# A change to a kernel

A Trainium2 kernel in raw Bass. Each change is traced through the code before it is run; then its result is given, and at the end why.

## The inputs

From the reference program:

~~~python
D_MODEL = 1024
BATCH = 1
SEQ = 256
DEPTH = 2
GRID_W = 64
CTX_LEN = 256
HEAD_DIM = 64
A_HEADS = 8
A_KV_HEADS = 2
A_GROUP = A_HEADS // A_KV_HEADS
B_HEADS = 4
C_GROUPS = 4
C_GROUP_DIM = 64
C_WIDTH = C_GROUPS * C_GROUP_DIM
POOL_WINDOWS = (2, 4, 8, 16)
NA_WIN_ROWS = 8
NA_WIN_COLS = 16
Q_BLOCK = 128
ROPE_THETA = 10000.0
AXIS_ROPE_DIM = HEAD_DIM // 2
N_BRANCHES = 3
D_FF = 2816
N_EXPERTS = 8
TOP_K = 2
D_FF_EXPERT = 3584
N_DENSE_LAYERS = (DEPTH + 1) // 2
N_MOE_LAYERS = DEPTH // 2
EPS = 1e-6
A_Q = A_HEADS * HEAD_DIM
A_KV = A_KV_HEADS * HEAD_DIM
B_W = B_HEADS * HEAD_DIM
IN_SPLITS = (A_Q, A_KV, A_KV, B_W, B_W, B_W, C_WIDTH, N_BRANCHES * D_MODEL)
IN_COLS = sum(IN_SPLITS)
kernel_name = "hybrid_parallel_gqa_natten_pool_moe_diffusion"
_drawn_inputs = setup_inputs
def setup_inputs(seed: int = 0) -> dict:
    key = jax.random.key(seed)
    ks = jax.random.split(key, 32)
    f32 = jnp.float32
    D = D_MODEL
    def nrm(k, shape, scale):
        return jax.random.normal(k, shape, f32) * scale
    return {
        "x": nrm(ks[0], (BATCH, SEQ, D), 1.0),
        "c": nrm(ks[1], (BATCH, D), 1.0),
        "ctx": nrm(ks[2], (BATCH, CTX_LEN, D), 1.0),
        "c_ctx": nrm(ks[3], (D,), 1.0),
        "w_mod": nrm(ks[4], (DEPTH, D, 6 * D), 0.5 * D ** -0.5),
        "b_mod": nrm(ks[5], (DEPTH, 6 * D), 0.02),
        "norm1_g": 1.0 + nrm(ks[6], (DEPTH, D), 0.02),
        "norm2_g": 1.0 + nrm(ks[7], (DEPTH, D), 0.02),
        "w_in": nrm(ks[8], (DEPTH, D, IN_COLS), D ** -0.5),
        "q_norm_g": 1.0 + nrm(ks[9], (DEPTH, HEAD_DIM), 0.02),
        "k_norm_g": 1.0 + nrm(ks[10], (DEPTH, HEAD_DIM), 0.02),
        "na_rel_bias": nrm(ks[11], (DEPTH, B_HEADS, 2 * NA_WIN_ROWS - 1, 2 * NA_WIN_COLS - 1), 0.5),
        "pool_w": nrm(ks[12], (DEPTH, C_GROUPS, C_GROUP_DIM, C_GROUP_DIM), C_GROUP_DIM ** -0.5),
        "pool_scale": 1.0 + nrm(ks[13], (DEPTH, C_WIDTH), 0.1),
        "w_branch_a": nrm(ks[14], (DEPTH, A_Q, D), A_Q ** -0.5),
        "w_branch_b": nrm(ks[15], (DEPTH, B_W, D), B_W ** -0.5),
        "w_branch_c": nrm(ks[16], (DEPTH, C_WIDTH, D), C_WIDTH ** -0.5),
        "w_out": nrm(ks[17], (DEPTH, D, D), D ** -0.5),
        "ffn_w1": nrm(ks[18], (N_DENSE_LAYERS, D, D_FF), D ** -0.5),
        "ffn_w3": nrm(ks[19], (N_DENSE_LAYERS, D, D_FF), D ** -0.5),
        "ffn_w2": nrm(ks[20], (N_DENSE_LAYERS, D_FF, D), D_FF ** -0.5),
        "router_w": nrm(ks[21], (N_MOE_LAYERS, D, N_EXPERTS), D ** -0.5),
        "router_b": nrm(ks[22], (N_MOE_LAYERS, N_EXPERTS), 0.01),
        "moe_w1": nrm(ks[23], (N_MOE_LAYERS, N_EXPERTS, D, D_FF_EXPERT), D ** -0.5),
        "moe_w3": nrm(ks[24], (N_MOE_LAYERS, N_EXPERTS, D, D_FF_EXPERT), D ** -0.5),
        "moe_w2": nrm(ks[25], (N_MOE_LAYERS, N_EXPERTS, D_FF_EXPERT, D), D_FF_EXPERT ** -0.5),
        "final_g": 1.0 + nrm(ks[26], (D,), 0.02),
    }
def setup_inputs(seed=0):
    import zlib
    import numpy as np
    out = dict(_drawn_inputs(seed))
    spreads = {}
    factors = {'norm1_g': 7.039,
     'norm2_g': 3.814,
     'q_norm_g': 8.0,
     'k_norm_g': 8.0,
     'na_rel_bias': 5.724,
     'router_b': 4.63,
     'final_g': 2.79}
    for name, (base, spread) in spreads.items():
        noise = np.random.default_rng([zlib.crc32(name.encode()), seed]).standard_normal(out[name].shape)
        drawn = base * np.exp(spread * noise) if base else spread * noise
        out[name] = __import__('jax').numpy.asarray(drawn.astype(out[name].dtype))
    for name, factor in factors.items():
        out[name] = (out[name] * factor).astype(out[name].dtype)
    return out
~~~

## The kernel

This version passes the check below. Parts that the changes do not touch are left out, as marked.

~~~python
from contextlib import ExitStack
import numpy as np
import concourse.bass as bass
from concourse import mybir
F32 = mybir.dt.float32
F32R = mybir.dt.float32r
I32 = mybir.dt.int32
ALU = mybir.AluOpType
ACT = mybir.ActivationFunctionType
AX = mybir.AxisListType.X
P = 128
D = 1024
DC = D // P
S = 256
T = 2 * S
CTX, LAT = 0, 1
DEPTH = 2
HD = 64
GRID_W = 64
# ... lines 20 to 23 left out
N_EXPERTS = 8
F_EXPERT = 3584
GROUPS = F_EXPERT // 512
SLOTS = 96
PASSES = -(-S // SLOTS)
# ... lines 29 to 35 stand in the diff
_at = 0
for _name, _n in (("ident", P), ("ones", P), ("eps", 1), ("fold", 8), ("perm", P), ("before", P), ("blk2", 32), ("cos", S),
                  ("sin", S), ("wmask", GRID_W), ("iota", PASSES * SLOTS), ("lower", 64), ("pick", 8), ("rank_at", 8),
                  ("spare", 8)):
# ... lines 40 to 52 left out
N_VEC = _at
# ... lines 54 to 193 left out
SLABS, FILLS = schedule()
# ... lines 195 to 225 left out
for _g in range(GROUPS):
    EXPERT_SLABS += [("up", _g, _i) for _i in range(4)]
    if _g:
        EXPERT_SLABS += [("down", _g - 1, _i) for _i in range(2)]
# ... lines 230 to 237 stand in the diff
    STREAM += [("up", _n, _i) for _i in range(4)]
    if _n:
        STREAM += [("down", _n - 1, _i) for _i in range(2)]
STREAM += [("down", STEPS - 1, _i) for _i in range(2)]
STREAM_AT = {k: n for n, k in enumerate(STREAM)}
assert len(STREAM) == N_EXPERTS * N_EXPERT_SLABS
SCATTER_AT, GATHER_AT = 2, 5
PHASES = DC // 2
HALF_PHASES = PHASES // 2
RANK_AT = (0, 5, 1, 2, 6, 3, 4, 7)
# ... lines 248 to 262 stand in the diff
        def at(name, kb, shape, dt=F32):
            return nc.alloc_sbuf_tensor_at(name, shape, dt, offset=base + -(-int(kb * 1024) // 32) * 32)
        def sem(name):
            return ctx.enter_context(nc.semaphore(name))
        def psum(name, shape):
            return ctx.enter_context(nc.psum_tensor(name, shape, F32))
        ring = [at(f"slab{i}", 8 * i, [P, DC, 256]) for i in range(RING)]
        w_hi = [at(f"w_hi{i}", kb, [P, DC, 256], F32R) for i, kb in enumerate((24, 32, 64, 148, 168))]
# ... lines 271 to 295 left out
        PR = at("PR", 164, [P, 2, 2, T])
        PT = at("PT", 172, [P, 4, 4, S])
        QK_SQ = at("QK_SQ", 164, [P, 4, T])
        Q_SUMS = at("Q_SUMS", 172, [P, T])
        K_TOK = at("K_TOK", 184, [P, KEY_TILES, P])
        K_TOK_SQ = at("K_TOK_SQ", 186, [P, KEY_TILES, P])
        SQ_SUM, SQ = ({k: at(f"{n}{k[0]}{k[1]}", kb_ if k in ((0, 2), (1, 1)) else kb, [P, T])
                       for k in ((0, 1), (0, 2), (1, 1), (1, 2))}
                      for n, kb, kb_ in (("SQ_SUM", 176, 96), ("SQ", 180, 98)))
        TMP = at("TMP", 184, [P, 2, T])
        DT = at("DT", 164, [P, 2, T])
        H_FIRST = at("H_FIRST", 168, [P, 4, T])
        H_NEW = at("H_NEW", 88, [P, 4, T])
        PW = at("PW", 188, [P, 2, P])
        LOGITS = at("LOGITS", 184, [P, S])
        COND_ROW = at("COND_ROW", 164, [P, 2, D])
        row_slab = [at(f"row_slab{i}", kb, [P, 2, D]) for i, kb in enumerate((172, 180, 148))]
        CONST = at("CONST", 189, [P, N_CONST])
        VEC = at("VEC", 195, [P, N_VEC])
        kb = 195 + N_VEC * 4 / 1024
        small = {}
        for name, n in (("cond", 34 * DC), ("modrow", 512), ("mod0", 96), ("mod1", 96), ("scale1", 2 * DC), ("scale2", 2 * DC),
                        ("rms", 4), ("rrms", 4), ("qks", 32), ("qkr", 32), ("k_sums", 8), ("k_rms", 8), ("k_rrms", 8),
                        ("gq8", 1), ("router", 32 * DC), ("router_bias", N_EXPERTS),
                        ("sqrt", 1), ("mx", 48), ("nm", 48), ("rs", 48), ("ri", 48), ("t1", S)):
            kb = -(-kb * 1024 // 32) * 32 / 1024
# ... lines 322 to 346 stand in the diff
        W, POS = (at(n, 150 + i / 8, [P, 2, N_EXPERTS + 1]) for i, n in enumerate(("W", "POS")))
        PERM, MIXED = at("PERM", 185, [P, 8, 8]), at("MIXED", 185.25, [P, 2, 8, 8])
        KEY, PLACED, ORDERF, COUNT_AT = (at(n, 186 + i / 16, [P, 8]) for i, n in enumerate(
            ("KEY", "PLACED", "ORDERF", "COUNT_AT")))
        ORDER = at("ORDER", 186.25, [P, 8], I32)
        W_AT, POS_AT, POS_OVER = (at(n, 186.5 + i / 8, [P, 2, N_EXPERTS + 1]) for i, n in enumerate(
# ... lines 353 to 369 left out
        def mod_vec(layer, part, chunk, stream):
            col = (part * DC + chunk) * 2 + (1 - stream)
# ... lines 372 to 381 left out
        slab_in = [sem(f"slab_in{i}") for i in range(RING)]
# ... lines 383 to 426 left out
        moe_in = [sem(f"moe_in{i}") for i in range(MOE_RING)]
        onehot_ready, gathered, he_ready = sem("onehot_ready"), sem("gathered"), sem("he_ready")
        weighted_ready, he_dve_ready = sem("weighted_ready"), sem("he_dve_ready")
        last_turn, htok_act, htok_dve = sem("last_turn"), sem("htok_act"), sem("htok_dve")
# ... lines 431 to 442 left out
        def wait_full(eng, key):
            n = FILLS[key]
            eng.wait_ge(full[n % BANKS], n // BANKS + 1)
        def wait_taken(eng, key):
            n = FILLS[key]
            eng.wait_ge(free[n % BANKS], n // BANKS + 1)
        def wait_mod(eng, i):
            if i % 2:
                wait_full(eng, ("mod", i // 2))
            else:
                eng.wait_ge(first_pair_made, i // 2 + 1)
        def freed(key):
            return free[FILLS[key] % BANKS]
        def wait_parts(eng, key):
            eng.wait_ge(lo_pool, SPLITS[key] + 1)
            if key in SHARED:
                eng.wait_ge(lo_dve, SHARED.index(key) + 1)
        def low_part(eng, engine, key, lo_col, hi_col, done):
            n, at = SPLITS[key], SLABS[key]
            eng.wait_ge(hi_ready, n + 1)
            eng.wait_ge(slab_in[at % RING], 16 * (at // RING + 1))
            raw, hi, lo = (t[:].rearrange("p k n -> p (k n)")[:, lo_col:hi_col]
                           for t in (ring[at % RING], w_hi[SPLIT_PLACE[key]], w_lo[SPLIT_PLACE[key]]))
            engine.tensor_tensor(lo, raw, hi.bitcast(F32), ALU.subtract).then_inc(done, 1)
# ... lines 467 to 472 left out
        def wait_first_h_low(eng, c):
            if c in LOW_BY_DVE:
                eng.wait_ge(h_lo_dve[0, 1], LOW_BY_DVE.index(c) + 1)
            else:
                eng.wait_ge(h_lo_ready, LOW_BY_POOL.index(c) + 1)
        def wait_h_low(eng, key, c, s):
            eng.wait_ge(h_lo_dve[key], DC * s + c + 1)
# ... lines 480 to 485 left out
            return 2 * (j * tiles + first) + g
        def streams_of(layer):
            return (CTX, LAT) if layer == 0 else (LAT,)
# ... lines 489 to 495 stand in the diff
            eng.wait_ge(slab_used, i * N_EXPERT_SLABS + k + 1)
        up = [bank[0], bank[1]]
        down = [bank[2], bank[3]]
# ... lines 499 to 502 left out
        pair_gath = gath + [turned[1], wt_bank]
        first_gath = gath + down
        LAST_CHUNKS = (6, 7)
        def most_tokens(eng):
            eng.wait_ge(counts_ready, 2)
            return eng.value_load(MAXI[0:1, 0:1], min_val=0, max_val=S + SLOTS)
        def overflow_steps(eng, most, body, skip, final):
            with eng.If(most > SLOTS):
                eng.wait_ge(out_done, 16 * DC // 2)
                with eng.Fori(0, N_EXPERTS) as e:
                    count = eng.value_load(COUNT[0:1, bass.ds(e, 1)], min_val=0, max_val=S + SLOTS)
                    for again in range(1, PASSES):
                        i = e * (PASSES - 1) + (N_EXPERTS + again - 1)
                        with eng.If(count > SLOTS * again):
                            body(e, i, again)
                            eng.wait_ge(x_added, i * 4 + 4)
                            eng.sem_inc(step_over, 1)
                        with eng.Else():
                            skip()
                final(1)
        block = ctx.enter_context(nc.Block())
        @block.sync
        def _(sp):
# ... lines 526 to 539 left out
            def load_slab(n, key):
                if n >= RING:
                    before = order[n - RING]
                    if is_split(before):
                        wait_parts(sp, before)
                    else:
                        wait_mod(sp, before[1] // 2)
                dst = ring[n % RING].rearrange("p k n -> p (k n)")[:, 0:slab_size(key)]
                sp.dma_start(dst, slab_source(key)).then_inc(slab_in[n % RING], 16)
# ... lines 549 to 553 left out
            def side_load(i):
                n = OUT_OF_RING.index(i)
                if n < 2:
                    wait_full(sp, ("in", 0, ("u", 1)))
                else:
                    wait_mod(sp, OUT_OF_RING[n - 2])
# ... lines 560 to 564 left out
            def row_loads(n):
                if n == 4:
                    wait_full(sp, ("w3", 0, 0, 1, LAT))
                    sp.dma_start(COND_ROW[:].rearrange("p a n -> p (a n)"), a["cond_row"]).then_inc(cond_row_in, 16)
                for _ in range(ROW_LOADS.get(n, 0)):
                    r = next(row_at)
                    if r >= 3:
                        sp.wait_ge(rows_made, row_sums(r - 2))
                    sp.dma_start(row_slab[r % 3][:].rearrange("p a n -> p (a n)"), a["w_mod_rows"][r])\
                        .then_inc(row_in[r % 3], 16)
            sp.dma_start(VEC[:], a["vecs"]).then_inc(vecs_in, 16)
            start_mod(0)
            sp.dma_start(XT[:].rearrange("p k n -> p (k n)"), a["xt"]).then_inc(x_in, 16)
            sp.dma_start(CONST[:, 0:N_FIRST_CONST], a["consts"][:, 0:N_FIRST_CONST]).then_inc(consts_in, 16)
# ... lines 579 to 583 left out
            for n in range(2, len(order)):
# ... lines 585 to 587 left out
                if order[n] == ("in", 1, W_IN_BV):
                    wait_full(sp, last_fill(("in", 1, W_IN_BK)))
                    sp.dma_start(POOL[:].rearrange("p a g n -> p (a g n)"), a["pool_mat"]).then_inc(pool_in[1], 16)
                    sp.dma_start(BIAS[:].rearrange("p a h n -> p (a h n)"), a["rel_bias"][1]).then_inc(bias_in[1], 16)
# ... lines 592 to 600 left out
                        side_load(i + 1)
            def expert_load(k, e):
                kind, g, i = EXPERT_SLABS[k]
                if kind == "up":
# ... lines 605 to 618 stand in the diff
                return sp.value_load(ORDER[0:1, p:p + 1], min_val=0, max_val=N_EXPERTS - 1)
            expert_of = {}
            def stream_load(k):
                kind, n, i = STREAM[k]
                p, g = divmod(n, GROUPS)
                src, each = (a["moe_up"], 4) if kind == "up" else (a["moe_w2"], 2)
                row = (each * g + i) * P
                if p:
                    if p not in expert_of:
                        expert_of[p] = expert_at(p)
                    rows = src[bass.ds(expert_of[p] * (GROUPS * each * P) + row, P), :]
                else:
                    rows = src[row:row + P, :]
                sp.dma_start(moe_slab[k % MOE_RING][:].rearrange("p k n -> p (k n)"), rows)\
                    .then_inc(moe_in[k % MOE_RING], 16)
            wait_taken(sp, ("proj", 1, 3, 2, 1))
            for k in range(5):
                stream_load(k)
            for k in range(RING):
                wait_parts(sp, ("out", 1, 4 - RING + k))
                stream_load(5 + k)
            wait_full(sp, ("out", 1, 3, 1))
            for k in range(5 + RING, MOE_RING):
                stream_load(k)
            for k in range(MOE_RING, len(STREAM)):
                sp.wait_ge(slab_used, k - MOE_RING + 1)
                stream_load(k)
            def overflow(e, i, again):
# ... lines 647 to 649 left out
            def final(again):
                for c in (0, 6, 2, 4):
                    if c in LAST_CHUNKS:
                        sp.wait_ge(out_pool, 2 * again + 2)
                    else:
                        sp.wait_ge(out_ready, 6 * again + c + 2)
                    sp.dma_start(a["out"][:, S * c:S * (c + 2)], OUT[:, c:c + 2, :].rearrange("p k n -> p (k n)"))\
                        .then_inc(out_done, 16)
                if again:
# ... lines 659 to 665 stand in the diff
            lo_of = iter(SPLITS)
            def next_low_part():
                key = next(lo_of)
                if key in (("in", 0, 0), ("in", 0, 1)):
# ... lines 670 to 672 left out
            def h_low_parts(chunks):
                for c in chunks:
                    pool.wait_ge(h_hi_ready[0, 1], c + 1)
                    nc.gpsimd.tensor_tensor(H_LO[:, c, :], H_FIRST[:, c % 4, :], H_HI[:, c, :].bitcast(F32),
                                            ALU.subtract).then_inc(h_lo_ready, 1)
# ... lines 678 to 711 left out
            def final(again):
# ... lines 713 to 716 left out
            most = most_tokens(pool)
# ... lines 718 to 720 left out
        def _(pe):
# ... lines 722 to 728 left out
            def slab(key):
# ... lines 730 to 733 left out
                pe.wait_ge(slab_in[n % RING], 16 * (n // RING + 1))
# ... lines 735 to 776 left out
            def turned_mod(g):
                out = fill(("turned_mod", g))
                wait_taken(pe, ("mod", g))
                for m in range(2):
                    row = 256 * (g % 2) + P * m
# ... lines 782 to 988 left out
            def attention(layer):
                pairs, steps = attention_pairs(layer), attention_steps(layer)
                c_lat = lat_col(layer)
                def scores(n):
# ... lines 993 to 1004 left out
                    half = [slice(HD * g, HD * g + HD) for g in range(2)]
# ... lines 1006 to 1017 left out
                def turn(n):
                    stream = pairs[steps[n][0]][2]
                    for g in range(2):
# ... lines 1021 to 1023 left out
                        for t in range(4):
                            if stream == LAT:
                                src = P * t
                            else:
                                kt, qt = divmod(t, 2)
                                src = S * qt + P * kt
                            ins = nc.tensor.transpose(turned[g][:, P * t:P * t + P], PR[:, n % 2, g, src:src + P], ident)
                        ins.then_inc(turned_full[layer], 1)
                def values(p, n):
                    branch, j, stream = pairs[p]
                    cols = place(branch, j)[2]
# ... lines 1035 to 1193 left out
            def route():
# ... lines 1195 to 1218 left out
                for i in range(4):
                    half, t = divmod(i, 2)
# ... lines 1221 to 1232 left out
                mm(out[:, 8:24].rearrange("p (r e) -> p r e", r=2), ones,
                   SEL[:, 0, :].unsqueeze(1).to_broadcast([P, 2, N_EXPERTS]), start=False, stop=False,
                   skip_group_check=True)
                filled(mm(out[:, 16:24], ones, SEL[:, 1, :], start=False, stop=True, skip_group_check=True),
                       ("prefix",))
            def gather_phase(j, out, experts=2):
                n = experts * SLOTS
                for c in range(2):
# ... lines 1241 to 1247 stand in the diff
            def turn_weights(made):
                pe.wait_ge(weighted_ready, made)
                for t in range(2):
                    ins = nc.tensor.transpose(wt_bank[0:SLOTS, P * t:P * t + P], WEIGHTED[:, t, :], ident)
                ins.then_inc(weights_turned, 1)
            def token_groups(outs, rows, w, first, last):
                for t in range(len(rows)):
# ... lines 1255 to 1276 left out
            def wait_gathered(rows, j):
                pe.wait_ge((he_ready, he_dve_ready)[j % 2], rows + j // 2 + 1)
            def up_slab(i, w, he, rows, groups=3):
                for kk in range(2):
                    k = 2 * i + kk
                    if rows is not None and kk == 0:
                        wait_gathered(rows, i)
# ... lines 1284 to 1286 left out
            def down_slab(n, i, w, made, groups=3):
                g = n % GROUPS
                pe.wait_ge(ge_ready, made)
                for kk in range(2):
                    k = 2 * i + kk
                    first, last = g == 0 and k == 0, g == GROUPS - 1 and k == 3
                    rows = [GE[:, n % 2, t, 32 * k:32 * k + 32] for t in range(groups)]
# ... lines 1294 to 1301 left out
            def scatter_quarter(n, out, slots=SLOTS):
                for c in range(2):
                    col = P * (2 * n + c)
# ... lines 1305 to 1309 left out
            def stream():
                def slab_of(key):
                    k = STREAM_AT[key]
                    wait_stream_slab(pe, k)
                    return moe_slab[k % MOE_RING]
                def scatter(e, n):
                    pe.wait_ge(scatter_ready, e + 1)
                    wait_tokens_out(e, n, groups_at(e))
                    if n == 3 and e < N_EXPERTS - 1:
                        pe.wait_ge(x_added, 4 * e + 1)
                    scatter_quarter(n, last_gath[n] if e == N_EXPERTS - 1 else scatter_banks[n], SLOTS_AT[e])
# ... lines 1321 to 1327 stand in the diff
                        up_slab(i, slab_of(("up", n, i)), PLACE_AT[e], rows, groups_at(e))
                    if gather:
                        if e:
                            pe.wait_ge(x_added, 4 * e)
                        pe.wait_ge(onehot_ready, gather + 1)
                        for j in range(PHASES):
# ... lines 1334 to 1352 left out
                for n in range(4):
                    if n == 3:
                        beside(up[0], 1)
                    scatter(N_EXPERTS - 1, n)
            def expert(e, i, again):
                pe.wait_ge(onehot_ready, i + 1 - GATHERED_BEFORE)
                for j in range(PHASES):
                    if j >= 2:
                        wait_gathered(HALF_PHASES * (i - GATHERED_BEFORE), j - 2)
                    gather_phase(j, gath[j % 2], 1)
                turn_weights(i + 1)
# ... lines 1364 to 1370 stand in the diff
                        pe.wait_ge(gt_ready, i * GROUPS + g)
                    for half in range(2):
                        up_slab(half, slab_of(("up", g, half)), 0, rows)
                    for half in range(2, 4):
                        up_slab(half, slab_of(("up", g, half)), 0, rows)
                    if g:
                        for half in range(2):
                            down_slab(g - 1, half, slab_of(("down", g - 1, half)), i * GROUPS + g)
# ... lines 1379 to 1405 left out
            for j in range(PHASES):
                if j % 2 == 0:
                    pe.wait_ge(htok_act, j + 2)
                    pe.wait_ge(htok_dve, j + 2)
# ... lines 1410 to 1413 left out
            def skip():
                for s, n in ((gathered, PHASES), (weights_turned, 1), (slab_used, N_EXPERT_SLABS), (scattered, 4)):
                    pe.sem_inc(s, n)
            def final(again):
# ... lines 1418 to 1422 left out
            most = most_tokens(pe)
            overflow_steps(pe, most, expert, skip, final)
        @block.scalar
        def _(act):
            af = nc.scalar.activation
            hi_of = iter(SPLITS)
            def high_part():
                key = next(hi_of)
                act.wait_ge(slab_in[SLABS[key] % RING], 16 * (SLABS[key] // RING + 1))
# ... lines 1432 to 1446 left out
            def squares(key, lo, hi, chunks, src_ready):
                if chunks[0] == 0 and key != (0, 1):
                    af(small["sqrt"][:], eps, ACT.Sqrt)
                for c in chunks:
# ... lines 1451 to 1453 left out
                    af((sq_bank[c % 2] if 0 < c < DC - (key != (0, 1)) else SQ[key])[:, 0:hi - lo], XT[:, c, lo:hi], ACT.Square).then_inc(sq_ready[key], 1)
# ... lines 1455 to 1600 left out
            def attention(layer):
                pairs, steps = attention_pairs(layer), attention_steps(layer)
                def exps(n):
# ... lines 1604 to 1608 left out
                    for g in range(2):
                        key = ("score", layer, n, g)
                        for qt in (t,) if stream == LAT else range(2):
                            lo, hi = (0, T) if stream == LAT else (S * qt, S * qt + S)
                            col = 4 * p + 2 * qt + g
# ... lines 1614 to 1618 left out
                def turned_copy(n):
                    p, t = steps[n]
                    for g in range(2):
# ... lines 1622 to 1624 left out
                        if pairs[p][2] == LAT:
                            dst = PT[:, (2 * p + g) % 4, :, P * t:P * t + P]
                            src = turned[g][:].rearrange("p (t n) -> p t n", t=4)
                        else:
                            dst = PT[:, (2 * p + g) % 4, 0:2, :]
                            src = turned[g][:].rearrange("p (t n) -> p t n", t=2)
                        af(dst, src, ACT.Copy).then_inc(turned_out[layer], 1)
                def result(p):
                    branch, j, stream = pairs[p]
                    chunk = j if branch == "A" else 4 + j
                    col = lat_col(layer) if stream == LAT else 0
                    act.wait_ge(pv_full[layer], p + 1)
                    af(Y[:, chunk, col:col + S], pv_bank[:, 0:S], ACT.Copy).then_inc(y_ready[layer], 1)
# ... lines 1638 to 1726 left out
            def gathered_out(made, j, place, experts, src):
                act.wait_ge(gathered, made)
                rows = src[:, 0:2 * experts * SLOTS].rearrange("p (c e n) -> p c e n", c=2, e=experts)
                for c in range(2):
                    k = 2 * j + c
                    ins = af(HE[:, place:place + experts, k, :], rows[:, c], ACT.Identity,
                             scale=small["scale2"][:, 2 * k:2 * k + 1], bias=mod_vec(1, 3, k, LAT))
                ins.then_inc(he_ready, 1)
# ... lines 1735 to 1741 left out
            def token_high_parts(e):
                weight = SLOT_W[:, e % 2:e % 2 + 1]
                act.wait_ge(slot_w_ready, e + 1)
                af(YTOK_HI[:, 0:512], down[0][0:SLOTS, :], ACT.Copy, scale=weight).then_inc(ytok_hi, 1)
                act.wait_ge(ylast_ready, 3 * e + 1)
                af(YTOK_HI[:, 512:768], down[1][0:SLOTS, 0:256], ACT.Copy, scale=weight).then_inc(ytok_hi, 1)
                act.wait_ge(ylast_ready, 3 * e + 3)
                af(YTOK_HI[:, 768:1024], YLAST[:], ACT.Copy, scale=weight).then_inc(ytok_hi, 1)
            def narrow_token_high_parts(e):
# ... lines 1751 to 1755 left out
                for half in range(2):
                    act.wait_ge(ylast_ready, 3 * e + 2 + half)
                    af(hi[:, half, 1, :], YMOVED[:, 256 * half:256 * half + 256], ACT.Copy, scale=weight)\
                        .then_inc(ytok_hi, 1)
            def last_token_high_parts():
# ... lines 1761 to 1763 left out
                af(YTOK_HI[:, 0:512], down[0][0:SLOTS, :], ACT.Copy, scale=weight).then_inc(ytok_hi, 1)
                act.wait_ge(ylast_ready, 3 * e + 1)
                af(YTOK_HI[:, 512:768], down[1][0:SLOTS, 0:256], ACT.Copy, scale=weight).then_inc(ytok_hi, 1)
                act.wait_ge(ytok_lo, 3 * e + 1)
                for t in range(2):
                    af(YLAST[32 * t:32 * t + 32, :], down[0][96:128, 256 * t:256 * t + 256], ACT.Copy)\
                        .then_inc(ylast_ready, 1)
                act.wait_ge(ylast_ready, 3 * e + 3)
                af(YTOK_HI[:, 768:1024], YLAST[:], ACT.Copy, scale=weight).then_inc(ytok_hi, 1)
            def stream():
                for n in range(STEPS):
                    e, g = divmod(n, GROUPS)
# ... lines 1776 to 1782 stand in the diff
                        act.wait_ge(slab_used, STREAM_AT["down", n - 1, 1] + 1)
                        (token_high_parts if groups_at(e - 1) == 3 else narrow_token_high_parts)(e - 1)
                act.wait_ge(slab_used, STREAM_AT["down", STEPS - 1, 1] + 1)
                (last_token_high_parts if groups_at(N_EXPERTS - 1) == 3 else
                 lambda: narrow_token_high_parts(N_EXPERTS - 1))()
            def expert(e, i, again):
                for j in range(0, PHASES, 2):
                    gathered_out(PHASES * (i - GATHERED_BEFORE) + j + 1, j, 0, 1, gath[0])
# ... lines 1791 to 1793 left out
                wait_slab_used(act, N_EXPERT_SLABS - 1, i)
# ... lines 1795 to 1839 left out
            for i in range(4):
                half, t = divmod(i, 2)
                if i < 3:
                    key = ("turn", i)
                    wait_full(act, key)
                    src = acc(key)
                else:
                    act.wait_ge(last_turn, 1)
                    src = turned[1]
# ... lines 1849 to 1851 left out
            af(EX[:], R1[:], ACT.Exp).then_inc(ex_ready, 1)
# ... lines 1853 to 1856 left out
            def skip():
                for s, n in ((he_ready, HALF_PHASES), (se_ready, GROUPS), (ytok_hi, 3)):
                    act.sem_inc(s, n)
            def final(again):
                for c in range(DC):
                    act.wait_ge(x_added, 4 * N_EXPERTS * PASSES if again else 4 * (N_EXPERTS - 1) + c // 2 + 1)
# ... lines 1863 to 1865 left out
                af(RMSF[:], up[0][:, 0:S], ACT.Sqrt, scale=1.0 / D, bias=eps).then_inc(final_rms, 1)
# ... lines 1867 to 1870 left out
            most = most_tokens(act)
            overflow_steps(act, most, expert, skip, final)
        @block.vector
        def _(dve):
# ... lines 1875 to 1880 left out
            def mod(i):
                if i % 2 == 0:
                    return
                key, row = ("mod", i // 2), 256 * (i // 2 % 2)
                wait_full(dve, key)
                v.tensor_copy(small["modrow"][:, row:row + 256], acc(key)[:, 0:256]).then_inc(freed(key), 1)
            def turned_mod(g):
# ... lines 1888 to 1890 left out
                for q in range(2):
                    chunk = DC * q + 4 * part if g < 2 else DC * part + 4 * q
                    lo = VEC_COLS["bmod", layer][0] + chunk
                    src = acc(key)[:, 0:16].rearrange("p (m a s r) -> p a s m r", m=2, a=2, s=2)[:, q]
# ... lines 1895 to 1921 left out
            def row_rrms(key, tiles):
                wait_taken(dve, ("stat", key))
                v.reciprocal(small["rrms"][:, 0:tiles], small["rms"][:, 0:tiles]).then_inc(rrms_ready[key], 1)
# ... lines 1925 to 1937 left out
            def first_norm():
# ... lines 1939 to 1957 left out
                def h_low(c):
                    dve.wait_ge(h_hi_ready[key], c + 1)
                    v.tensor_tensor(H_LO[:, c, :], H_FIRST[:, c % 4, :], H_HI[:, c, :].bitcast(F32),
                                    ALU.subtract).then_inc(h_lo_dve[key], 1)
# ... lines 1962 to 2102 left out
            def qk_norm(layer):
                lo, hi = x_range(layer)
                cols = 8 * (4 if layer == 0 else 2)
# ... lines 2106 to 2212 left out
            def merge(layer):
# ... lines 2214 to 2221 left out
                for k in range(0, DC, 2):
                    dve.wait_ge(y_hi_ready[layer], k // 2 + 1)
                    v.tensor_tensor(Y_LO[:, k:k + 2, 0:nq], Y[:, k:k + 2, 0:nq], Y_HI[:, k:k + 2, 0:nq].bitcast(F32),
                                    ALU.subtract).then_inc(y_lo_ready[layer], 1)
# ... lines 2226 to 2265 left out
            def mod_rows(n):
                for _ in range(n):
# ... lines 2268 to 2276 left out
                    col = (part * DC + 2 * i + m) * 2
                    k = row_sums(r) + m * streams
                    if streams == 2:
                        if k:
                            dve.wait_ge(rows_made, k - 1)
                        v.scalar_tensor_tensor(COND_ROW[:, 0, :], w, 1.0, COND_ROW[:, 1, :], ALU.mult, ALU.mult,
                                               accum_out=MOD[layer][:, col + 1:col + 2]).then_inc(rows_made, 1)
                        dve.wait_ge(rows_made, k + 1)
                    v.scalar_tensor_tensor(w, w, 1.0, turned_pair[:], ALU.mult, ALU.mult,
                                           accum_out=MOD[layer][:, col:col + 1]).then_inc(rows_made, 1)
# ... lines 2287 to 2332 left out
            def route():
# ... lines 2334 to 2359 left out
                src = acc(("prefix",))
# ... lines 2361 to 2364 left out
                v.tensor_copy(COUNTF[:], src[:, 16:24]).then_inc(freed(("prefix",)), 1)
# ... lines 2366 to 2401 left out
                                     const("spare").unsqueeze(1).to_broadcast([P, 2, 8]), ALU.add))
            def token_low_part(i):
                half, t = divmod(i, 2)
# ... lines 2405 to 2412 stand in the diff
            def onehot(experts, pos, again=0):
                iota = const("iota")[:, SLOTS * again:SLOTS * (again + 1)]
                for n, e in enumerate(experts):
                    for t in range(2):
                        ins = v.tensor_scalar(ONEHOT[:, t, n, :], iota, pos[:, t, bass.ds(e, 1)], None, ALU.is_equal)
# ... lines 2418 to 2424 left out
            def gathered_out(made, j, place, experts, src):
                dve.wait_ge(gathered, made)
                rows = src[:, 0:2 * experts * SLOTS].rearrange("p (c e n) -> p c e n", c=2, e=experts)
                for c in range(2):
                    k = 2 * j + c
                    ins = v.tensor_scalar(HE[:, place:place + experts, k, :], rows[:, c],
                                          small["scale2"][:, 2 * k:2 * k + 1], mod_vec(1, 3, k, LAT), ALU.mult, ALU.add)
                ins.then_inc(he_dve_ready, 1)
# ... lines 2433 to 2450 left out
            def scatter_matrix(e):
                dve.wait_ge(weights_turned, e + 1)
                v.tensor_scalar(SCATTER[:], wt_bank[0:SLOTS, 0:S], 0.0, None, ALU.is_gt).then_inc(scatter_ready, 1)
                v.tensor_reduce(SLOT_W[:, e % 2:e % 2 + 1], wt_bank[0:SLOTS, 0:S], AX, ALU.add)\
                    .then_inc(slot_w_ready, 1)
            def token_low_parts(e, stream_end=False):
# ... lines 2457 to 2460 left out
                def low(src, lo, hi):
                    v.scalar_tensor_tensor(YTOK_LO[:, lo:hi], src, weight, YTOK_HI[:, lo:hi].bitcast(F32),
                                           ALU.mult, ALU.subtract).then_inc(ytok_lo, 1)
# ... lines 2464 to 2475 left out
            def narrow_token_low_parts(e, stream_end=False):
                weight = SLOT_W[0:64, e % 2:e % 2 + 1]
                hi, lo = (t[0:64, :].rearrange("p (a b n) -> p a b n", a=2, b=2) for t in (YTOK_HI, YTOK_LO))
                dve.sem_inc(ylast_ready, 1)
                dve.wait_ge(ytok_hi, 3 * e + 1)
                for half in range(2):
                    v.tensor_copy(YMOVED[:, 256 * half:256 * half + 256],
                                  down[0][64:128, 256 * half:256 * half + 256]).then_inc(ylast_ready, 1)
                v.scalar_tensor_tensor(lo[:, :, 0, :], down[0][0:64, :].rearrange("p (a n) -> p a n", a=2), weight,
                                       hi[:, :, 0, :].bitcast(F32), ALU.mult, ALU.subtract).then_inc(ytok_lo, 1)
                for half in range(2):
                    dve.wait_ge(ytok_hi, 3 * e + 2 + half)
                    if stream_end and half:
                        add_quarter(0, 4 * e + 1, last_gath[0])
                    v.scalar_tensor_tensor(lo[:, half, 1, :], YMOVED[:, 256 * half:256 * half + 256], weight,
                                           hi[:, half, 1, :].bitcast(F32), ALU.mult, ALU.subtract).then_inc(ytok_lo, 1)
# ... lines 2492 to 2498 left out
            def stream():
                for n in range(STEPS):
                    e, g = divmod(n, GROUPS)
                    if n == 0:
                        order()
# ... lines 2504 to 2510 stand in the diff
                        scatter_matrix(e)
                    if g == SCATTER_AT and e + 1 < N_EXPERTS:
                        if next_gather(e):
                            dve.wait_ge(gathered, PHASES * next_gather(e))
                            onehot(GATHERS[next_gather(e)], POS_AT)
                        weighted(e + 1, POS_AT, W_AT)
                    if n == SCATTER_AT + 1:
                        most = most_tokens(dve)
# ... lines 2519 to 2527 left out
            def expert(e, i, again):
# ... lines 2529 to 2535 left out
                wait_slab_used(dve, N_EXPERT_SLABS - 1, i)
# ... lines 2537 to 2567 left out
            most = stream()
            def skip():
                for s, n in ((onehot_ready, 1), (weighted_ready, 1), (he_dve_ready, HALF_PHASES), (gt_ready, GROUPS), (ge_ready, GROUPS),
                             (scatter_ready, 1), (slot_w_ready, 1), (ylast_ready, 3), (ytok_lo, 3), (x_added, 4)):
                    dve.sem_inc(s, n)
            def final(again):
# ... lines 2574 to 2582 left out
def constants():
# ... lines 2584 to 2603 left out
    col = p % GRID_W
# ... lines 2605 to 2632 left out
def layout(x, c, ctx, c_ctx, w_mod, b_mod, norm1_g, norm2_g, w_in, q_norm_g, k_norm_g, na_rel_bias, pool_w,
# ... lines 2634 to 2637 left out
    cols = (heads[:, None] * HD + np.arange(HD)).reshape(-1)
    w_in = np.concatenate([w_in[:, :, cols], w_in[:, :, 512:]], axis=2)
    a["w_mod"] = np.concatenate([slabs(w) for w in w_mod])[:4 * MOD_GROUPS]
    rows = np.concatenate([w.T for w in w_mod]).reshape(-1, 2, P, D).transpose(0, 2, 1, 3)
# ... lines 2642 to 2700 left out
~~~

## The check

Each version is built for the chip and then run in the instruction-level simulator with its race detector on. The run must end, and the outputs must be finite and agree with the reference within bounds. A version can fail by a data race, a semaphore race, a deadlock, NaN or inf, wrong values, a read of memory that it has not written, or a refusal by the build. The simulator fills memory that was never written with NaN and refuses most reads of bytes that still belong to an earlier tile.

## Change 1, to the kernel above

~~~diff
--- before.py
+++ after.py
@@ -29,7 +29,8 @@
 EPS = 1e-6
 SLAB = 2048
 RING = 3
-MOE_RING = 14
+MOE_RING = 16
+OVER_RING = 14
 BANKS = 5
 MASKED = -1e30
 CONST_COLS = {}
@@ -230,8 +231,10 @@
 EXPERT_SLABS += [("down", GROUPS - 1, _i) for _i in range(2)]
 EXPERT_AT = {k: n for n, k in enumerate(EXPERT_SLABS)}
 N_EXPERT_SLABS = len(EXPERT_SLABS)
-ROUNDS = N_EXPERT_SLABS // MOE_RING
-assert ROUNDS * MOE_RING == N_EXPERT_SLABS
+ROUNDS = N_EXPERT_SLABS // OVER_RING
+assert ROUNDS * OVER_RING == N_EXPERT_SLABS
+STREAM_ROUNDS = N_EXPERTS * N_EXPERT_SLABS // MOE_RING
+assert STREAM_ROUNDS * MOE_RING == N_EXPERTS * N_EXPERT_SLABS
 STEPS = N_EXPERTS * GROUPS
 STREAM = []
 for _n in range(STEPS):
@@ -248,15 +251,15 @@
 WIDE = 5
 SLOTS_AT = [SLOTS if rank < WIDE else 64 for rank in RANK_AT]
 assert PASSES * SLOTS >= S + SLOTS - min(SLOTS_AT)
-GATHERS = ((0,), (1, 2), (3, 4), (5, 6), (7,))
-PLACE_AT = (0, 1, 2, 0, 1, 2, 3, 0)
+GATHERS = ((0,), (1, 2), (4, 3), (5, 6), (7,))
+PLACE_AT = (0, 1, 2, 1, 0, 1, 2, 0)
 GATHER_OF = {e: n for n, experts in enumerate(GATHERS) for e in experts}
 GATHERED_BEFORE = N_EXPERTS - len(GATHERS)
 def groups_at(e):
     return SLOTS_AT[e] // 32
 def next_gather(e):
     n = GATHER_OF[e] + 1
-    return n if e == GATHERS[n - 1][-1] and n < len(GATHERS) else None
+    return n if e == max(GATHERS[n - 1]) and n < len(GATHERS) else None
 def build(nc, a):
     with ExitStack() as ctx:
         base = -(-nc.sbuf_base // 32) * 32
@@ -322,25 +325,25 @@
             small[name] = at(f"s_{name}", kb, [P, n])
             kb += n * 4 / 1024
         assert kb <= 207, kb
-        late_kb = [56, 64, 88, 96, 104] + [8 * ((len(SLABS) + i) % RING) for i in range(RING)] + [24, 32, 40, 48, 72, 80]
+        late_kb = [56, 64, 88, 96, 104] + [8 * ((len(SLABS) + i) % RING) for i in range(RING)] + [24, 32, 40, 48, 72, 80, 141, 173]
         moe_slab = [at(f"moe_slab{i}", kb_, [P, 2, 1024]) for i, kb_ in enumerate(late_kb)]
         assert len(moe_slab) == MOE_RING
         HTOK_HI = at("HTOK_HI", 152, [P, 2, D], F32R)
-        HTOK_LO = [at(f"HTOK_LO{t}", kb_, [P, D], F32R) for t, kb_ in enumerate((112, 144))]
-        HE = at("HE", 132, [P, 4, DC, SLOTS])
+        HTOK_LO = at("HTOK_LO", 116, [P, DC, T], F32R)
+        HE = at("HE", 132, [P, 3, DC, SLOTS])
         SE = at("SE", 160, [P, 2, 384])
         GT = at("GT", 163, [P, 2, 384])
         GE = at("GE", 166, [P, 2, 3, P])
-        YTOK_HI = at("YTOK_HI", 173, [SLOTS, D], F32R)
+        YTOK_HI = at("YTOK_HI", 112, [SLOTS, D], F32R)
         YTOK_LO = at("YTOK_LO", 169, [SLOTS, D], F32R)
-        YLAST = at("YLAST", 180, [SLOTS, 256])
-        YMOVED = at("YMOVED", 180, [64, 512])
-        SLOT_W = at("SLOT_W", 182, [SLOTS, 2])
-        ONEHOT = at("ONEHOT", 177, [P, 2, 2, SLOTS], F32R)
+        YLAST = at("YLAST", 182.5, [SLOTS, 256])
+        YMOVED = at("YMOVED", 182.5, [64, 512])
+        SLOT_W = at("SLOT_W", 184.75, [SLOTS, 2])
+        ONEHOT = at("ONEHOT", 181, [P, 2, 2, SLOTS], F32R)
         WEIGHTED = at("WEIGHTED", 188, [P, 2, SLOTS])
-        SCATTER = at("SCATTER", 179, [SLOTS, S], F32R)
-        R1 = at("R1", 148, [P, 2, 8])
-        CMP = at("CMP", 148.25, [P, 2, 8, 8])
+        SCATTER = at("SCATTER", 187, [SLOTS, S], F32R)
+        R1 = at("R1", 183, [P, 2, 8])
+        CMP = at("CMP", 183.25, [P, 2, 8, 8])
         CMP2 = at("CMP2", 149, [P, 2, 8, 8])
         RANK, SEL, EX, POS1 = (at(n, 149.5 + i / 8, [P, 2, 8]) for i, n in enumerate(
             ("RANK", "SEL", "EX", "POS1")))
@@ -489,7 +492,7 @@
         def lat_col(layer):
             return S if layer == 0 else 0
         def wait_expert_slab(eng, k, i):
-            eng.wait_ge(moe_in[k % MOE_RING], i * (16 * ROUNDS) + 16 * (k // MOE_RING + 1))
+            eng.wait_ge(moe_in[k % OVER_RING], i * (16 * ROUNDS) + 16 * (STREAM_ROUNDS - N_EXPERTS * ROUNDS + k // OVER_RING + 1))
         def wait_stream_slab(eng, k):
             eng.wait_ge(moe_in[k % MOE_RING], 16 * (k // MOE_RING + 1))
         def wait_slab_used(eng, k, i):
@@ -605,14 +608,14 @@
                     src, row, n = a["moe_up"], (4 * g + i) * P, GROUPS * 4 * P
                 else:
                     src, row, n = a["moe_w2"], (2 * g + i) * P, GROUPS * 2 * P
-                sp.dma_start(moe_slab[k % MOE_RING][:].rearrange("p k n -> p (k n)"),
-                             src[bass.ds(e * n + row, P), :]).then_inc(moe_in[k % MOE_RING], 16)
+                sp.dma_start(moe_slab[k % OVER_RING][:].rearrange("p k n -> p (k n)"),
+                             src[bass.ds(e * n + row, P), :]).then_inc(moe_in[k % OVER_RING], 16)
             def expert_head(e):
-                for k in range(MOE_RING):
+                for k in range(OVER_RING):
                     expert_load(k, e)
             def expert_rest(e, i):
-                for k in range(MOE_RING, N_EXPERT_SLABS):
-                    wait_slab_used(sp, k - MOE_RING, i)
+                for k in range(OVER_RING, N_EXPERT_SLABS):
+                    wait_slab_used(sp, k - OVER_RING, i)
                     expert_load(k, e)
             def expert_at(p):
                 sp.wait_ge(order_ready, 1)
@@ -659,7 +662,7 @@
                     sp.wait_ge(out_done, 16 * DC)
             most = most_tokens(sp)
             final(0)
-            overflow_steps(sp, most, overflow, lambda: [sp.sem_inc(s, 16 * ROUNDS) for s in moe_in], final)
+            overflow_steps(sp, most, overflow, lambda: [sp.sem_inc(s, 16 * ROUNDS) for s in moe_in[0:OVER_RING]], final)
             sp.wait_ge(out_done, 16 * DC // 2)
         @block.gpsimd
         def _(pool):
@@ -1241,7 +1244,7 @@
                     col = P * (2 * j + c)
                     for b in range(2):
                         for t in range(2):
-                            src = (HTOK_HI[:, t, col:col + P], HTOK_LO[t][:, col:col + P])[b]
+                            src = (HTOK_HI[:, t, col:col + P], HTOK_LO[:, 4 * t + j, P * c:P * c + P])[b]
                             ins = mm(out[:, n * c:n * c + n], src, ONEHOT[:, t, 0:experts, :],
                                      start=b == 0 and t == 0, stop=b == 1 and t == 1)
                 ins.then_inc(gathered, 1)
@@ -1321,7 +1324,7 @@
                 for n in range(STEPS):
                     e, g = divmod(n, GROUPS)
                     gather = next_gather(e) if g == GATHER_AT else None
-                    rows = HALF_PHASES * GATHER_OF[e] if g == 0 and e == GATHERS[GATHER_OF[e]][0] else None
+                    rows = HALF_PHASES * GATHER_OF[e] if g == 0 and e == min(GATHERS[GATHER_OF[e]]) else None
                     if n:
                         pe.wait_ge(gt_ready, n)
                     for i in range(2):
@@ -1364,7 +1367,7 @@
                 def slab_of(key):
                     k = EXPERT_AT[key]
                     wait_expert_slab(pe, k, i)
-                    return moe_slab[k % MOE_RING]
+                    return moe_slab[k % OVER_RING]
                 for g in range(GROUPS):
                     rows = HALF_PHASES * (i - GATHERED_BEFORE) if g == 0 else None
                     if g:
@@ -1776,7 +1779,7 @@
                     gather = next_gather(e) if g == GATHER_AT else None
                     if gather:
                         for j in range(0, PHASES, 2):
-                            gathered_out(PHASES * gather + j + 1, j, PLACE_AT[e + 1], len(GATHERS[gather]), pair_gath[j])
+                            gathered_out(PHASES * gather + j + 1, j, PLACE_AT[GATHERS[gather][0]], len(GATHERS[gather]), pair_gath[j])
                     act.wait_ge(slab_used, STREAM_AT["up", n, 3] + 1)
                     (silu if groups_at(e) == 3 else narrow_silu)(n)
                     if e and g == 0:
@@ -2405,8 +2408,10 @@
                 dve.wait_ge(htok_act, i + 1)
                 src = acc(("turn", i)) if i < 3 else turned[1]
                 cols = slice(512 * half, 512 * half + 512)
-                v.scalar_tensor_tensor(HTOK_LO[t][:, cols], src[:], small["rrms"][:, t:t + 1],
-                                       HTOK_HI[:, t, cols].bitcast(F32), ALU.mult, ALU.subtract).then_inc(htok_dve, 1)
+                v.scalar_tensor_tensor(HTOK_LO[:, 4 * t + 2 * half:4 * t + 2 * half + 2, 0:S],
+                                       src[:].rearrange("p (k n) -> p k n", k=2), small["rrms"][:, t:t + 1],
+                                       HTOK_HI[:, t, cols].bitcast(F32).rearrange("p (k n) -> p k n", k=2), ALU.mult,
+                                       ALU.subtract).then_inc(htok_dve, 1)
                 dve.wait_ge(htok_dve, i + 1)
                 if i < 3:
                     dve.sem_inc(freed(("turn", i)), 1)
@@ -2504,7 +2509,7 @@
                     gather = next_gather(e) if g == GATHER_AT else None
                     if gather:
                         for j in range(1, PHASES, 2):
-                            gathered_out(PHASES * gather + j + 1, j, PLACE_AT[e + 1], len(GATHERS[gather]), pair_gath[j])
+                            gathered_out(PHASES * gather + j + 1, j, PLACE_AT[GATHERS[gather][0]], len(GATHERS[gather]), pair_gath[j])
                     if g == SCATTER_AT:
                         for q in range(4 if e else 0):
                             add_quarter(q, 4 * (e - 1) + q + 1, scatter_banks[q])
~~~

### Trace

**Step 1. The hunks in order.**
- Constants: `MOE_RING` goes 14 to 16, and `OVER_RING = 14` is new.
- `ROUNDS` is now counted in `OVER_RING`. `STREAM_ROUNDS` is new, with an assert.
- `GATHERS` becomes `(4, 3)` in third place and `PLACE_AT` changes. `next_gather` uses `max`.
- Memory map: `late_kb` gains 141 and 173. `HTOK_LO` becomes one tile at 116. `HE` shrinks to three places. `YTOK_HI`, `YLAST`, `YMOVED`, `SLOT_W`, `ONEHOT`, `SCATTER`, `R1` and `CMP` move.
- `wait_expert_slab`, `expert_load`, `expert_head`, `expert_rest`, the SP skip and the overflow `slab_of` use `OVER_RING` and semaphores `moe_in[0:14]`.
- `gather_phase` reads `HTOK_LO[:, 4 * t + j, P * c:P * c + P]`.
- `rows` in the PE stream uses `min`.
- ACT and DVE `gathered_out` calls use `PLACE_AT[GATHERS[gather][0]]`.
- `token_low_part` writes the new `HTOK_LO` view.

**Step 2. Ring counts.** Is `N_EXPERT_SLABS` divisible as asserted? `GROUPS` = 3584 / 512 = 7. The list holds 7 x 4 + 7 x 2 = 42 slabs. 42 / 14 = 3 = `ROUNDS`. The stream has 8 x 42 = 336 slabs, and 336 / 16 = 21 = `STREAM_ROUNDS`. Both asserts hold. After the stream each `moe_in` holds 16 x 21. The first overflow expert has i = 8 and waits for 8 x 48 + 16 x (21 - 24 + 0 + 1) = 384 - 32 = 352 = 16 x 22, which is one more load. The last slab, k = 41, waits for 16 x 24. The skip adds 16 x 3 to the 14 semaphores used. At i = 9 the base moves by 48. The counts agree.

**Step 3. Stream refill.** For k = 16 the wait is `sp.wait_ge(slab_used, k - MOE_RING + 1)` = 1, so slab 0 has been consumed. For k = 335 it is 320, and slab 319 shares place 15 with 335. `wait_stream_slab` asks for 16 x (k // 16 + 1), which ends at 336 = 16 x 21. Only one load per semaphore is in flight, since the refill follows the use. This holds.

**Step 4. HE places with three slots.** The gathers land thus: expert 0 at place 0; experts 1, 2 at places 1, 2; experts 4, 3 at places 0, 1; experts 5, 6 at places 1, 2; expert 7 at place 0. The third gather is made at e = 2, g = 5, since `max((1, 2))` is 2. Places 0 and 1 belonged to experts 0 and 1, both finished, while expert 2 reads place 2. The fourth is made at e = 4, which reads place 0; places 1 and 2 are dead. The last is made at e = 6 (place 2) into place 0. The column order comes from `onehot(GATHERS[...])`, which enumerates 4 then 3, and `PLACE_AT[4]` = 0 starts the slice, so 3 lands at place 1 as listed. The wait for rows falls at e = `min((4, 3))` = 3, the first reader. No clash arises.

**Step 5. The low part of the tokens.** For i = 2 (half 1, t = 0) the write is chunks 2 to 3 of `HTOK_LO`, 256 columns each, so shapes are [P, 2, 256] throughout. Phase j = 3, c = 1 reads chunk 3, columns 128 to 255, which is token column 384 + 512 = 896 = `P * (2 * j + c)` with j = 3 and c = 1. Checking that: chunk 3 holds columns 768 to 1023, and 768 + 128 = 896. The index is right. The view spans 116 to 132 KiB but touches only the first 1 KiB of each 2 KiB chunk. What else lives there is in left-out lines 271 to 295.

**Step 6. The late memory map, in KiB.** `HE` = 3 x 8 x 96 x 4 B = 9 KiB: 132 to 141. Slab 14: 141 to 149, ending at `CMP2`. `YTOK_LO`: 169 to 173. Slab 15: 173 to 181. `ONEHOT`: 1.5 KiB, 181 to 182.5. `YMOVED`: 182.5 to 184.5. `SLOT_W` at 184.75, `PERM` at 185, `SCATTER` 187 to 188, `WEIGHTED` from 188. `YTOK_HI`: 112 to 116, after the slab at 104. Apart from `YLAST` and `YMOVED`, which both start at 182.5, the printed stream buffers are disjoint among themselves. `R1` and `CMP` at 183 share bytes with `YLAST`, whose first write follows expert 0, and with `YMOVED`, whose first write follows expert 1, both long after routing.

**Step 7. Who still owns 173 to 181 when slab 15 is first loaded?** The load is in the prologue:
`wait_full(sp, ("out", 1, 3, 1))`
`for k in range(5 + RING, MOE_RING):`
This loop was k = 8 to 13 and is now k = 8 to 15. The only waits before k = 15 are the ones already passed: the last is that PE has filled the bank of output slab 3, half 1, i.e. chunk 7 of layer 1's output projection.

The older names over these bytes are `PT` (172 to 188), `H_FIRST`, `row_slab`, a `w_hi` place at 168, and `SQ_SUM` and `SQ`. For the last two the dictionary puts keys (0, 2) and (1, 1) at 96 and 98, and the others, (0, 1) and (1, 2), at 176 and 180. So `SQ_SUM[1, 2]` lies at 176 to 178 and `SQ[1, 2]` at 180 to 182. Key (1, 2) is the second norm of layer 1, the one in front of the experts.

**Step 8. Is that norm finished at the wait?** `squares` writes, for c = 7,
`(sq_bank[c % 2] if 0 < c < DC - (key != (0, 1)) else SQ[key])[:, 0:hi - lo]`.
With key (1, 2) the bound is 0 < c < 7, so c = 0 and c = 7 both go to `SQ[1, 2]`. The width is 256 columns, 1 KiB: 180 to 181. Slab 15 covers exactly that KiB.

The input is `XT[:, 7, ...]` after the residual of chunk 7. That residual needs the fill ("out", 1, 3, 1), the same fill that releases SP. So ACT's write of chunk 7 comes after the PE event, and the DMA into 173 to 181 comes after the same event, with no edge between the two. A DMA queue orders nothing against ACT; the DMA page of the Trainium skill ("DMA: Bandwidth & Descriptors") gives only the completion semaphore as ordering, and here the hazard is at the issue side, where SP holds no wait on the norm. `SQ_SUM[1, 2]` at 176 lies wholly inside the slab too; its uses are in left-out lines.

The old layout had no slab in this region: the last places were 24 to 88. `YTOK_HI` and `ONEHOT` there were written by ACT and DVE in the expert stage.

**Step 9. Remaining places.** Slab 14 at 141 to 149 is loaded under the same wait; its earlier owners are partly in left-out lines. New operands are SBUF tiles on DVE, ACT and PE, with legal engines and dtypes. The passing `GE`, `SE` and `GT` are untouched.

**Step 10. Forecast.** Ring counts, gather places and the token view close. The fault is the first load of slab 15, unordered against ACT's square of chunk 7 in `SQ[1, 2]` (and its later readers). The missing order exists on every schedule, so the race detector should report it before wrong values in the norm can matter. Expected: a data race.

Verdict before the run: it fails with a data race (chance of passing: 7 in 100).

### Result

The version failed with a data race.

~~~text
RaceCondition: Single-core race (core 0)
WRITE(moe_slab15_158) without proper synchronization with prior op READ(SQ_SUM12_104) which is PE instruction #5430, but this WRITE is only synchronized with PE instructions through #5422. The current op is SDMA packets on HWDGE queue of SP (qSPDynamicHW) engines 0,1,2,3,4,5,6,7,8,9,10,11,12,13,14,15 (#158 on engine 0).
Prior Instruction I-10461 :  PE Matmult wait:S[sq_summed3]>=6 out=[dt.float32@bank2_set:[[512, 128], [1, 1]]] in=[dt.float32@CONST_119_set+128:[[1505, 128], [1, 1]], dt.float32@SQ_SUM12_104_set:[[512, 128], [1, 128]]] start_tensor_calc=True stop_tensor_calc=False tile_size=(128, 128) tile_position=(0, 0) 
Current Instruction I-518 :  SP DMACopy out=[dt.float32@moe_slab15_158_set:[[2048, 128], [1, 2048]]] in=[dt.float32@in_moe_w2_set+786432:[[2048, 128], [1, 2048]]] queue=qSPDynamicHW mode=Copy oob_is_err=True cce_op=AluOpType.bypass single_packet=False ant_dge_precooked=True  update:S[moe_in15]+=16
~~~

## Trying a fix

Step 8 found this missing edge; the message catches its `SQ_SUM[1, 2]` side: PE #5430 reads `SQ_SUM12_104`, while the SP wait reaches only #5422 before I-518 writes `moe_slab15`. Waiting for the `("prefix",)` fill before both added slabs places their loads after the norm.

~~~diff
--- before.py
+++ after.py
@@ -643,4 +643,6 @@
             wait_full(sp, ("out", 1, 3, 1))
             for k in range(5 + RING, MOE_RING):
+                if k == OVER_RING:
+                    wait_full(sp, ("prefix",))
                 stream_load(k)
             for k in range(MOE_RING, len(STREAM)):
~~~

PE likely fills the prefix bank after routing has consumed the norm, so the edge covers PE's reads of `SQ_SUM[1, 2]` and `SQ[1, 2]`. Routing needs neither slab 14 nor 15, so no cycle is visible, and no count or address changes. The remaining risk is another moved buffer, such as `SCATTER` at 187 or `YTOK_HI` at 112, meeting an owner in a left-out line. A pass is more likely than not. Chance of passing: 72 in 100.

The patched version passed the check.

The pass confirms that the patched wait removes the reported race; the patched version was not run on a chip. It adds more order than the message asks for: the reported read needs slab 15 to follow only the norm's sums, but slab 15 waits for `("prefix",)`, and slab 14, which no message named, waits too. That this fill follows the norm was inferred across left-out lines.

## Why change 1 failed

A wait releases a buffer only if it follows the last use of every tile on those bytes. The DMA page of the Trainium skill, "DMA: Bandwidth & Descriptors", puts any semaphore wait on the issuing sequencer, so SP has to hold the load itself. Before the change the prologue loop ended at k = 13 and no slab lay in 173 to 181. A chip could read weight bytes as sums of squares (not run).

The trace in hindsight. The forecast was right, and steps 7 and 8 decided it. Steps 8 and 10 centred on ACT's chunk 7 write to `SQ[1, 2]`; the reported pair is the `SQ_SUM` read, on a tile that step 8 placed "wholly inside the slab" while leaving its uses to unseen lines. The `SQ` pair is likely, but the message does not show it.

That the chunk 7 residual waits for the same fill also rested on left-out lines. Step 7's list of older names is incomplete: `Q_SUMS`, at 172 to 174, also covers the slab's first KiB. Step 9's doubt about slab 14 is not settled by the patched version, since it delays that slab as well.

To carry over. When a buffer, such as a new slot of a prefetch ring, is placed over bytes of an earlier phase, list every tile placed at those bytes and check that the wait before the buffer's first write follows each tile's last use, not just the end of the preceding matmul.
